# A change to a kernel

A Trainium2 kernel in Tile for eight cores. Each change is traced through the code before it is run; then its result is given, and at the end why.

## The reference

~~~python
import math
import jax
import jax.numpy as jnp
from jax import lax
import numpy as np
D_MODEL = 1024
BATCH = 1
SEQ = 1024
DEPTH = 1
D_INNER = 2 * D_MODEL
D_ATTN = D_INNER // 2
D_SSM = D_INNER - D_ATTN
SB_HEAD_DIM = 64
SB_HEADS = D_ATTN // SB_HEAD_DIM
SSM_HEAD_DIM = 64
SSM_HEADS = D_SSM // SSM_HEAD_DIM
SSM_GROUPS = 2
SSM_STATE = 128
CONV_WIDTH = 4
SSD_CHUNK = 128
Q_BLOCK = 128
NORM_EPS = 1e-6
D_XBC = D_SSM + 2 * SSM_GROUPS * SSM_STATE
D_PROJ = 4 * D_ATTN + D_XBC + SSM_HEADS + D_SSM
DT_MIN = 1e-3
DT_MAX = 1e-1
kernel_name = "hybrid_stickbreak_ssd_layer"
def rms_norm(x, gain):
    xf = x.astype(jnp.float32)
    y = xf * lax.rsqrt(jnp.mean(xf * xf, axis=-1, keepdims=True) + NORM_EPS)
    return (y * gain.astype(jnp.float32)).astype(x.dtype)
def stick_breaking_attention(q, k, v):
    seq = q.shape[1]
    scale = q.shape[-1] ** -0.5
    outs = []
    for blk in range(seq // Q_BLOCK):
        start = blk * Q_BLOCK
        end = start + Q_BLOCK
        z = jnp.einsum("bqhd,bkhd->bhqk", q[:, start:end], k[:, :end]).astype(jnp.float32) * scale
        t_idx = start + jnp.arange(Q_BLOCK)[:, None]
        s_idx = jnp.arange(end)[None, :]
        mask = s_idx < t_idx
        log_beta = jax.nn.log_sigmoid(z)
        log_one_minus = jnp.where(mask, jax.nn.log_sigmoid(-z), 0.0)
        tail = lax.cumsum(log_one_minus, axis=3, reverse=True) - log_one_minus
        weights = jnp.exp(jnp.where(mask, log_beta + tail, -jnp.inf))
        outs.append(jnp.einsum("bhqk,bkhd->bqhd", weights.astype(v.dtype), v[:, :end]))
    return jnp.concatenate(outs, axis=1)
def causal_depthwise_conv(u, w, b):
    ch = u.shape[-1]
    y = lax.conv_general_dilated(
        u, w[:, None, :].astype(u.dtype), window_strides=(1,),
        padding=[(CONV_WIDTH - 1, 0)], dimension_numbers=("NWC", "WIO", "NWC"),
        feature_group_count=ch)
    return y + b.astype(u.dtype)
def ssd_scan(xs, dt, a, b_in, c_in, d_skip):
    bsz, seq, nh, hp = xs.shape
    ng, ns = b_in.shape[-2:]
    hpg = nh // ng
    nc = seq // SSD_CHUNK
    cl = SSD_CHUNK
    xf = xs.astype(jnp.float32)
    xdt = (xf * dt[..., None]).reshape(bsz, nc, cl, ng, hpg, hp)
    bc = b_in.astype(jnp.float32).reshape(bsz, nc, cl, ng, ns)
    cc = c_in.astype(jnp.float32).reshape(bsz, nc, cl, ng, ns)
    log_decay = (dt * a).reshape(bsz, nc, cl, ng, hpg).transpose(0, 1, 3, 4, 2)
    a_cum = jnp.cumsum(log_decay, axis=-1)
    causal = jnp.tril(jnp.ones((cl, cl), dtype=bool))
    seg = a_cum[..., :, None] - a_cum[..., None, :]
    decay = jnp.exp(jnp.where(causal, seg, -jnp.inf))
    cb = jnp.einsum("bclgn,bcsgn->bcgls", cc, bc)
    y_diag = jnp.einsum("bcgrls,bcsgrp->bclgrp", cb[:, :, :, None] * decay, xdt)
    decay_to_end = jnp.exp(a_cum[..., -1:] - a_cum)
    chunk_states = jnp.einsum("bclgn,bcgrl,bclgrp->bcgrpn", bc, decay_to_end, xdt)
    chunk_decay = jnp.exp(a_cum[..., -1])
    def step(h, inp):
        st, dec = inp
        return h * dec[..., None, None] + st, h
    h0 = jnp.zeros((bsz, ng, hpg, hp, ns), jnp.float32)
    _, prev = lax.scan(step, h0, (jnp.moveaxis(chunk_states, 1, 0), jnp.moveaxis(chunk_decay, 1, 0)))
    prev = jnp.moveaxis(prev, 0, 1)
    y_off = jnp.einsum("bclgn,bcgrpn,bcgrl->bclgrp", cc, prev, jnp.exp(a_cum))
    y = (y_diag + y_off).reshape(bsz, seq, nh, hp)
    return y + xf * d_skip.astype(jnp.float32)[:, None]
def setup_float32(seed: int = 0) -> dict:
    key = jax.random.key(0)
    ks = jax.random.split(key, 16)
    f = jnp.float32
    nrm = jax.random.normal
    x = nrm(ks[0], (BATCH, SEQ, D_MODEL), f)
    c = nrm(ks[1], (BATCH, D_MODEL), f)
    w_ada = nrm(ks[2], (DEPTH, D_MODEL, 3 * D_MODEL), f) * D_MODEL ** -0.5
    b_ada = 0.02 * nrm(ks[3], (DEPTH, 3 * D_MODEL), f)
    norm_in_gain = 1.0 + 0.1 * nrm(ks[4], (DEPTH, D_MODEL), f)
    w_in = nrm(ks[5], (DEPTH, D_MODEL, D_PROJ), f) * D_MODEL ** -0.5
    conv_w = nrm(ks[6], (DEPTH, CONV_WIDTH, D_XBC), f) * CONV_WIDTH ** -0.5
    conv_b = 0.02 * nrm(ks[7], (DEPTH, D_XBC), f)
    dt0 = jnp.exp(jax.random.uniform(ks[8], (DEPTH, SSM_HEADS), f, math.log(DT_MIN), math.log(DT_MAX)))
    dt_bias = dt0 + jnp.log(-jnp.expm1(-dt0))
    a_log = jnp.log(jax.random.uniform(ks[9], (DEPTH, SSM_HEADS), f, 1.0, 16.0))
    d_skip = 1.0 + 0.1 * nrm(ks[10], (DEPTH, SSM_HEADS), f)
    sb_norm_gain = 1.0 + 0.1 * nrm(ks[11], (DEPTH, D_ATTN), f)
    ssm_norm_gain = 1.0 + 0.1 * nrm(ks[12], (DEPTH, D_SSM), f)
    w_out = nrm(ks[13], (DEPTH, D_INNER, D_MODEL), f) * D_INNER ** -0.5
    norm_f_gain = 1.0 + 0.1 * nrm(ks[14], (D_MODEL,), f)
    return {"x": x, "c": c, "w_ada": w_ada, "b_ada": b_ada, "norm_in_gain": norm_in_gain,
            "w_in": w_in, "conv_w": conv_w, "conv_b": conv_b, "dt_bias": dt_bias,
            "a_log": a_log, "d_skip": d_skip, "sb_norm_gain": sb_norm_gain,
            "ssm_norm_gain": ssm_norm_gain, "w_out": w_out, "norm_f_gain": norm_f_gain}
def reference_float32(x, c, w_ada, b_ada, norm_in_gain, w_in, conv_w, conv_b, dt_bias, a_log,
              d_skip, sb_norm_gain, ssm_norm_gain, w_out, norm_f_gain):
    bsz, seq, _ = x.shape
    splits = [D_ATTN, 2 * D_ATTN, 3 * D_ATTN, 4 * D_ATTN, 4 * D_ATTN + D_XBC,
              4 * D_ATTN + D_XBC + SSM_HEADS]
    c_act = jax.nn.silu(c)
    for layer in range(DEPTH):
        mod = c_act @ w_ada[layer] + b_ada[layer]
        shift, scale, gate = jnp.split(mod, 3, axis=-1)
        h = rms_norm(x, norm_in_gain[layer]) * (1.0 + scale[:, None, :]) + shift[:, None, :]
        proj = h @ w_in[layer]
        q, k, v, z_attn, xbc, dt_raw, z_ssm = jnp.split(proj, splits, axis=-1)
        o = stick_breaking_attention(
            q.reshape(bsz, seq, SB_HEADS, SB_HEAD_DIM),
            k.reshape(bsz, seq, SB_HEADS, SB_HEAD_DIM),
            v.reshape(bsz, seq, SB_HEADS, SB_HEAD_DIM)).reshape(bsz, seq, D_ATTN)
        y_attn = rms_norm(o, sb_norm_gain[layer]) * jax.nn.silu(z_attn)
        xbc = jax.nn.silu(causal_depthwise_conv(xbc, conv_w[layer], conv_b[layer]))
        xs, b_ssm, c_ssm = jnp.split(xbc, [D_SSM, D_SSM + SSM_GROUPS * SSM_STATE], axis=-1)
        dt = jax.nn.softplus((dt_raw + dt_bias[layer]).astype(jnp.float32))
        a = -jnp.exp(a_log[layer].astype(jnp.float32))
        y = ssd_scan(xs.reshape(bsz, seq, SSM_HEADS, SSM_HEAD_DIM), dt, a,
                     b_ssm.reshape(bsz, seq, SSM_GROUPS, SSM_STATE),
                     c_ssm.reshape(bsz, seq, SSM_GROUPS, SSM_STATE), d_skip[layer])
        y = y.reshape(bsz, seq, D_SSM).astype(x.dtype)
        y_ssm = rms_norm(y * jax.nn.silu(z_ssm), ssm_norm_gain[layer])
        mixed = jnp.concatenate([y_attn, y_ssm], axis=-1) @ w_out[layer]
        x = x + gate[:, None, :] * mixed
    return rms_norm(x, norm_f_gain)
_drawn_inputs = setup_float32
def setup_float32(seed=0):
    import zlib
    import numpy as np
    out = dict(_drawn_inputs(seed))
    spreads = {}
    factors = {'conv_b': 7.982, 'd_skip': 4.35}
    for name, (base, spread) in spreads.items():
        noise = np.random.default_rng([zlib.crc32(name.encode()), seed]).standard_normal(out[name].shape)
        drawn = base * np.exp(spread * noise) if base else spread * noise
        out[name] = jnp.asarray(drawn.astype(out[name].dtype))
    for name, factor in factors.items():
        out[name] = (out[name] * factor).astype(out[name].dtype)
    return out
def setup_inputs():
    return {k: jnp.asarray(v).astype(jnp.bfloat16) for k, v in setup_float32(0).items()}
def reference(**inputs):
    out = reference_float32(**{k: v.astype(jnp.float32) for k, v in inputs.items()})
    return jax.tree.map(lambda v: v.astype(jnp.bfloat16), out)
~~~

## The kernel

This version passes the check below. Parts that the changes do not touch are left out, as marked.

~~~python
from concourse import mybir, bass
BF = mybir.dt.bfloat16
F = mybir.dt.float32
ACT = mybir.ActivationFunctionType
OP = mybir.AluOpType
G = [list(range(8))]
NEG = -30000.0
EPS = 1e-6
PIECES = ((0, 512), (512, 256), (768, 256))
def input_shard_spec():
    ax = ("core_a", "core_b", "hbm")
    return {
# ... lines 13 to 20 left out
def kernel(tc, ins, outs):
# ... lines 22 to 24 left out
    with tc.sbuf_pool(name="const", bufs=1) as cp, tc.sbuf_pool(name="work", bufs=2) as wp, \
            tc.psum_pool(name="zps", bufs=2) as zp, tc.psum_pool(name="mps", bufs=2) as mp, \
            tc.psum_pool(name="ops", bufs=1) as op_:
        def mm_bank(name="mm"):
            return mp.tile([128, 512], F, name=name, tag="mm")
        def T(shape, dt, name):
            return cp.tile(shape, dt, name=name)
        def load(eng, t, src):
            eng.dma_start(out=t, in_=src)
        region = tc.manual_schedule()
        region.__enter__()
        ag = T([128, 8, 3], F, "ag")
# ... lines 37 to 49 stand in the diff
        load(nc.sync, bada[:], ins["b_ada"][:, :])
        vec1 = T([8, 128], BF, "vec1")
        load(nc.sync, vec1[:], ins["norm_in_gain"][0, :].rearrange("(k p) -> k p", p=128))
        w_r = w_in[0, :, :].rearrange("(k p) n -> p k n", p=128)
        W = {}
        def loadw(name, off, width=128, tile_=None, lo=0):
            t = tile_ or T([128, 8, width], BF, "w" + name)
            load(nc.sync, t[:, :, lo:lo + width], w_r[:, :, bass.ds(off, width)])
            W[name] = t
# ... lines 59 to 69 stand in the diff
        prev = T([128, 8, 128], BF, "prev")
        kaug = [T([128, 8, 128], BF, f"kaug{h}") for h in range(2)]
# ... lines 72 to 82 stand in the diff
        def sel(name, in0, steps, shape=(128, 128), dtype=BF):
            t = T(list(shape), dtype, name)
            nc.gpsimd.memset(t[:], in0)
            for cmp, fill, base, cm, pat in steps:
# ... lines 87 to 89 left out
        ident = sel("ident", 0.0, [(OP.not_equal, 1.0, 0, 1, -1)])
        mhalf = T([128, 8], F, "mhalf")
# ... lines 92 to 94 left out
        def rest_consts():
            for h in range(2):
                for odd in range(2):
                    b = 64 * (1 - h) + 32 * odd
                    t = kaug[h][b:b + 32, :, :]
                    nc.gpsimd.affine_select(out=t, in_=t, compare_op=OP.is_gt, fill=0.0, base=odd,
                                            pattern=[[-1, 8], [0, 128]], channel_multiplier=2)
# ... lines 102 to 108 left out
        blk = T([128, 5, 32], BF, "blk")
# ... lines 110 to 115 left out
        vt = T([128, 32], F, "vt")
        gA = T([128, 8], F, "gA")
        cact = T([128, 8], BF, "cact")
        aexp = T([128, 2], F, "aexp")
        agf = ag[:].rearrange("p r f -> p (r f)")
        shift = agf[:, 0:8]
        def square(t, on_act):
            junk = wp.tile([128, 1024], BF, name="junk", tag="junk")
            if on_act:
                nc.scalar.activation(out=junk[:], in_=xt[t][:], func=ACT.Square, accum_out=ssq[:, t:t + 1])
            else:
                nc.vector.scalar_tensor_tensor(out=junk[:], in0=xt[t][:], scalar=1.0, in1=xt[t][:], op0=OP.mult,
                                               op1=OP.mult, accum_out=ssq[:, t:t + 1])
        def scale(t):
            nc.vector.tensor_scalar(out=xt[t][:], in0=xt[t][:], scalar1=rstd[:, t:t + 1], scalar2=None, op0=OP.mult)
        def root(t):
# ... lines 132 to 145 stand in the diff
        scale(1)
        root(3)
# ... lines 148 to 170 stand in the diff
                nc.tensor.matmul(mps[:, j:j + 1], lhsT=wada[:, k, j * 128:(j + 1) * 128], rhs=cact[:, k:k + 1],
# ... lines 172 to 233 stand in the diff
        def zs_half(half):
            ps = proj_cm("zs", half)
# ... lines 236 to 256 stand in the diff
        nc.vector.tensor_copy(out=hbc[:], in_=hT[:, :, bass.ds((pv % 4) * 256, 260)])
# ... lines 258 to 275 stand in the diff
        coll_a.__exit__(None, None, None)
# ... lines 277 to 283 stand in the diff
        for pc, (t0, n) in enumerate(PIECES):
            m = n // 8
            g = 128 // m
            geo[pc] = (t0, n, m, g, 1024 // g)
        xown, gfin, gate2 = {}, {}, {}
        def out_operands():
            for pc in range(3):
                t0, n, m, g, cw = geo[pc]
# ... lines 292 to 304 left out
        gate = xt[1]
        pair = {}
        def make_gate():
            nc.vector.tensor_copy(out=gbf[:], in_=agf[:, 16:24])
            for hf in range(2):
                gps = mm_bank()
                for i in range(4):
# ... lines 312 to 322 stand in the diff
                g2 = T([128, cw], BF, f"gate2_{m}")
# ... lines 324 to 345 stand in the diff
        ld = T([128, 8, 2], F, "ld")
        ldf = ld[:].rearrange("p c h -> p (c h)")
        dtb = T([128, 8, 2], F, "dtb")
        dt = T([128, 8, 2], F, "dt")
        nacum = T([128, 16], F, "nacum")
        hi32 = T([128, 128], BF, "hi32")
        acs = T([128, 48], F, "acs")
        exps = T([128, 48], F, "exps")
        ea = exps[:, 0:16]
        dsk = T([128, 1], F, "dsk")
        gah = T([128, 1], F, "gah")
        tza = xt[0]
        def prep_x():
            xps = mp.tile([128, 8, 128], BF, name="xps", tag="mm")
            for cidx in range(8):
                nc.tensor.transpose(xps[:, cidx, :], xsc[:, cidx * 128:(cidx + 1) * 128], ident[:])
            nc.vector.tensor_tensor(out=xdt[:].rearrange("p c h d -> p (c h) d"), in0=xps[:].rearrange("p c (h d) -> p (c h) d", h=2),
                                    in1=dt[:].rearrange("p c h -> p (c h)").unsqueeze(2).to_broadcast([128, 16, 64]), op=OP.mult)
        def prep_b():
            nc.vector.tensor_copy(out=bcg[:].rearrange("p r a f -> p r (a f)"), in_=bcr[:, bass.ds(pvg * 4, 4), :])
            bps = mp.tile([128, 8, 128], BF, name="bps", tag="mm")
            for cidx in range(8):
                nc.tensor.transpose(bps[:, cidx, :], BC(0, cidx), ident[:])
            nc.vector.tensor_copy(out=btok[:], in_=bps[:])
        def prep_a():
            aps = mm_bank()
            for i, m in enumerate((triu, strict, allones)):
                for p in range(2):
# ... lines 374 to 391 stand in the diff
                dst = kaug[h][64 * h:64 * h + 64, half * 4:half * 4 + 4, :].rearrange("p j s -> p (j s)")
                nc.vector.tensor_copy(out=dst, in_=ps[64 * h:64 * h + 64, :])
        def za_half(half):
            ps = proj_cm("za", half)
            nc.vector.tensor_copy(out=gz["za"][:, half * 512:(half + 1) * 512], in_=ps[:])
        def gate_za():
            nc.scalar.activation(out=tza[:], in_=gz["za"][:], func=ACT.Tanh, scale=0.5)
            nc.vector.scalar_tensor_tensor(out=gz["za"][:], in0=tza[:], scalar=1.0, in1=gz["za"][:], op0=OP.add, op1=OP.mult)
        def lo_of(t0, j):
            return max(0, j * 128 - t0)
        sp1 = T([128, 8, 2, 512], BF, "sp1")
        sp = [[xt[4 + j][:].rearrange("p (h t) -> p h t", h=2) for j in range(4)], [sp1[:, j, :, :] for j in range(8)]]
        def scores(t0, n, j, z, last):
            lo = lo_of(t0, j)
            diag = j * 128 >= t0
            for h in range(2):
                nc.tensor.matmul(z[:, h, lo:n], lhsT=kaug[h][:, j, :], rhs=qaug[h][:, t0 + lo:t0 + n],
                                 start=True, stop=(last and not diag))
                if diag:
                    nc.tensor.matmul(z[:, h, lo:lo + 128], lhsT=ident[:], rhs=negmask[:], start=False, stop=last)
        def pass1(qt, j):
            lo = lo_of(qt * 512, j)
# ... lines 414 to 441 stand in the diff
                nc.tensor.matmul(abv[:, a, :], lhsT=selc[:, col:col + 1].to_broadcast([128, 128]), rhs=acT[:], start=False, stop=(a == 3))
            for i in range(2):
                cidx = 2 * p + i
                nc.tensor.matmul(cbv[:, i, :], lhsT=BC(0, cidx), rhs=BC(1, cidx), start=True, stop=True)
                nc.tensor.matmul(cbv[:, 2 + i, :], lhsT=btok[:, cidx, :], rhs=xdte[:, cidx, :, :].rearrange("p h d -> p (h d)"),
                                 start=True, stop=True)
            dec = wp.tile([128, 4, 128], BF, name="dec", tag="dec")
# ... lines 449 to 454 left out
            for i in range(2):
# ... lines 456 to 459 left out
                for h in range(2):
                    stp = cbv[:, 2 + i, h * 64:(h + 1) * 64]
                    if cidx == 0:
                        nc.vector.tensor_copy(out=nxt[:, h, :], in_=stp)
                    else:
                        nc.vector.scalar_tensor_tensor(out=nxt[:, h, :], in0=hst[cidx % 2][:, h, :],
# ... lines 466 to 473 stand in the diff
                for h in range(2):
                    nc.tensor.matmul(yps[:, 0, i, h * 64:(h + 1) * 64], lhsT=Mt[p][:, 2 * i + h, :], rhs=xdt[:, cidx, h, :], start=True, stop=True)
            ytmp = wp.tile([128, 4, 64], F, name="ytmp", tag="ytmp")
            ytok = wp.tile([128, 256], BF, name="ytok", tag="ytok")
            nc.vector.tensor_tensor(out=ytmp[:], in0=yps[:, 1, :, :].rearrange("p c (h d) -> p (c h) d", h=2),
                                    in1=ea[:, 4 * p:4 * p + 4].unsqueeze(2).to_broadcast([128, 4, 64]), op=OP.mult)
            nc.vector.tensor_tensor(out=ytok[:], in0=yps[:, 0, :, :].rearrange("p c d -> p (c d)"),
                                    in1=ytmp[:].rearrange("p a d -> p (a d)"), op=OP.add)
            ytoks[p] = ytok
        def ssd_c(p):
            ytp = mp.tile([128, 256], BF, name="ytp", tag="mm")
            for i in range(2):
                nc.tensor.transpose(ytp[:, i * 128:(i + 1) * 128], ytoks[p][:, i * 128:(i + 1) * 128], ident[:])
            sl = slice(p * 256, (p + 1) * 256)
            ysk = wp.tile([128, 256], BF, name="ysk", tag="ysk")
            nc.vector.scalar_tensor_tensor(out=ysk[:], in0=xsc[:, sl], scalar=dsk[:, 0:1], in1=ytp[:], op0=OP.mult, op1=OP.add)
            yz = gz["zs"]
            nc.vector.tensor_tensor(out=yz[:, sl], in0=ysk[:], in1=yz[:, sl], op=OP.mult)
            pc = max(0, p - 1)
# ... lines 493 to 502 stand in the diff
            t0, n, m, g, cw = geo[pc]
            stp = mm_bank()
            for i in range(8):
                for d in range(g):
                    nc.tensor.matmul(stp[d * m:(d + 1) * m, i:i + 1], lhsT=sq[:, i * m:(i + 1) * m], rhs=ones1[:], start=True, stop=True,
                                     tile_position=(0, d * m))
            nc.vector.tensor_copy(out=pay[:, :, m], in_=stp[:, 0:8])
            nc.vector.tensor_tensor(out=pay[:, :, m + 1], in0=stp[:, 0:8], in1=pay[:, :, m], op=OP.subtract)
# ... lines 511 to 519 left out
        def ssd_send(pc):
            stats(pc, sqs[pc], pays[pc])
            a2a(recs[pc], pays[pc])
        gats = {pc: hT[:, :, 4 + t0:4 + t0 + geo[pc][4]] for pc, (t0, n) in enumerate(PIECES)}
        def attend(pc, work):
# ... lines 525 to 534 left out
            for j in range(0, top + 1):
                lo = lo_of(t0, j)
# ... lines 537 to 541 left out
                nc.scalar.activation(out=w[:, :, lo:n], in_=z[:, :, lo:n], func=ACT.Exp)
# ... lines 543 to 545 left out
                    av(pend)
                pend = (j, w, lo)
            av(pend)
# ... lines 549 to 559 stand in the diff
        acc = [T([128, geo[pc][4]], F, f"acc{pc}") for pc in range(3)]
        fin = T([128, 3], F, "fin")
        fsum = T([128, 3], F, "fsum")
        rf = T([128, 3], F, "rf")
        ob = [T([128, geo[pc][4]], BF, f"ob{pc}") for pc in range(3)]
        def half_proj(pc, rec, kb, col):
            t0, n, m, g, cw = geo[pc]
# ... lines 567 to 570 left out
            ps = mm_bank()
# ... lines 572 to 576 left out
        def ssm_proj(pc):
            ps, r, m, cw = half_proj(pc, recs[pc], 8, pc)
            nc.vector.scalar_tensor_tensor(out=acc[pc][:], in0=ps[:, 0:cw], scalar=r, in1=gate2[m][:], op0=OP.mult, op1=OP.mult)
            nc.vector.tensor_tensor(out=acc[pc][:], in0=acc[pc][:], in1=xown[pc][:], op=OP.add)
        def attn_proj(pc):
            ps, r, m, cw = half_proj(pc, reca[pc], 0, 3 + pc)
            nc.vector.scalar_tensor_tensor(out=acc[pc][:], in0=ps[:, 0:cw], scalar=r, in1=acc[pc][:], op0=OP.mult, op1=OP.add)
            junk2 = wp.tile([128, 512], BF, name="junk2", tag="sq")
            nc.scalar.activation(out=junk2[:, 0:cw], in_=acc[pc][:], func=ACT.Square, accum_out=fin[:, pc:pc + 1])
        def finish_a(pc):
            m = geo[pc][2]
            c1 = slice(pc, pc + 1)
            fp = mm_bank()
            nc.tensor.matmul(fp[:, 0:1], lhsT=pair[m][:].rearrange("p g m -> p (g m)"), rhs=fin[:, c1], start=True, stop=True)
            nc.vector.tensor_scalar(out=fsum[:, c1], in0=fp[:, 0:1], scalar1=1.0 / 1024, scalar2=EPS, op0=OP.mult, op1=OP.add)
            nc.gpsimd.tensor_tensor(out=rf[:, c1], in0=fsum[:, c1], in1=mhalf[:, 0:1], op=OP.pow)
        def finish_b(pc):
            t0, n, m, g, cw = geo[pc]
            nc.vector.scalar_tensor_tensor(out=ob[pc][:], in0=acc[pc][:], scalar=rf[:, pc:pc + 1], in1=gfin[m][:], op0=OP.mult, op1=OP.mult)
            gat = gats[pc]
            r = box["free"].pop()
            inc = box["cc"].remote_dma_broadcast_einops(gat, ob[pc][:], remote_sem=r, repeat="R p f -> S p R f")
# ... lines 599 to 667 stand in the diff
        finish_b(2)
        box["c"].__exit__(None, None, None)
        region.__exit__(None, None, None)
~~~

## The check

Each version is built for the chip and then run in the instruction-level simulator with its race detector on. The run must end, and the outputs must be finite and agree with the reference within bounds. A version can fail by a data race, a semaphore race, a deadlock, NaN or inf, wrong values, a read of memory that it has not written, or a refusal by the build. The simulator fills memory that was never written with NaN and refuses most reads of bytes that still belong to an earlier tile. Tile gives a tile its slot at its first write; tiles of one tag take their slots in the order in which the code first writes them, while other ready work may be reordered; a deadlock over slots is found when the kernel is built.

## Change 1, to the kernel above

~~~diff
--- before.py
+++ after.py
@@ -37,13 +37,13 @@
         bcr = T([128, 8, 512], BF, "bcr")
         coll_a = tc.collective(replica_groups=G, shared_outs=[ag[:], bcr[:]], sems=2)
         cca = coll_a.__enter__()
+        c_sb = T([128, 8], BF, "c_sb")
+        load(nc.scalar, c_sb[:], ins["c"][0, :].rearrange("(p k) -> p k", k=8))
+        hv = T([128, 3, 2], BF, "hv")
+        load(nc.scalar, hv[:, 1, :], ins["a_log"][0, :].partition_broadcast(128))
         xt = [T([128, 1024], BF, f"x{t}") for t in range(8)]
         for t in range(4):
             load(nc.sync, xt[t][:], x[0, t * 128:(t + 1) * 128, :])
-        c_sb = T([128, 8], BF, "c_sb")
-        load(nc.sync, c_sb[:], ins["c"][0, :].rearrange("(p k) -> p k", k=8))
-        hv = T([128, 3, 2], BF, "hv")
-        load(nc.sync, hv[:, 1, :], ins["a_log"][0, :].partition_broadcast(128))
         wada = T([128, 8, 384], BF, "wada")
         load(nc.sync, wada[:], ins["w_ada"][0, :, :].rearrange("(p k) n -> p k n", k=8))
         bada = T([1, 384], BF, "bada")
@@ -59,11 +59,16 @@
         ps_ = nc.sync.partition_id()
         psg = ps_ // 4
         loadw("xs", ps_ * 128 + 4096)
+        loadw("zs", ps_ * 128 + 5648)
+        vec = T([32, 128], BF, "vec")
+        nc.vector.memset(vec[:], 0.0)
+        for i, o in enumerate((ps_ * 128, psg * 128 + 1024, psg * 128 + 1280)):
+            load(nc.sync, vec[4 * i:4 * i + 4, :], ins["conv_w"][0, :, bass.ds(o, 128)])
+            load(nc.sync, vec[12 + i:13 + i, :], ins["conv_b"][:, bass.ds(o, 128)])
         def memv(t, v=0.0):
             nc.vector.memset(t, v)
         hT = T([128, 8, 1028], BF, "hT")
         raw = T([128, 1028], BF, "raw")
-        vec = T([32, 128], BF, "vec")
         vz = T([128, 8, 256], BF, "vz")
         ldd = T([128, 2, 48], BF, "ldd")
         acT = T([128, 128], BF, "acT")
@@ -72,11 +77,9 @@
         qaug = [T([128, 1024], BF, f"qaug{h}") for h in range(2)]
         memv(hT[:, :, 0:4])
         memv(raw[:, 0:4])
-        memv(vec[:])
-        for h in range(2):
-            b0 = 64 * (1 - h)
-            memv(kaug[h][b0:b0 + 64, :, :], -1.0)
-            memv(qaug[h][b0:b0 + 64, :])
+        memv(qaug[0][64:128, :])
+        memv(kaug[0][64:128, :, :], -1.0)
+        memv(kaug[1][0:64, :, :], -1.0)
         memv(ldd[:])
         memv(acT[:])
         memv(prev[:, 0, :])
@@ -132,14 +135,13 @@
             ms = wp.tile([128, 1], F, name="ms", tag="ms")
             nc.vector.tensor_scalar(out=ms[:], in0=ssq[:, t:t + 1], scalar1=1.0 / 1024, scalar2=EPS, op0=OP.mult, op1=OP.add)
             nc.gpsimd.tensor_tensor(out=rstd[:, t:t + 1], in0=ms[:], in1=mhalf[:, 0:1], op=OP.pow)
-        nc.scalar.activation(out=aexp[:, 0:1], in_=mhalf[:, 0:1], func=ACT.Exp)
-        square(0, True)
+        nc.scalar.activation(out=aexp[:], in_=hv[:, 1, :], func=ACT.Exp)
+        nc.scalar.activation(out=cact[:], in_=c_sb[:], func=ACT.Silu)
+        square(0, False)
         square(1, True)
-        nc.scalar.activation(out=aexp[:], in_=hv[:, 1, :], func=ACT.Exp)
-        square(2, True)
-        nc.scalar.activation(out=cact[:], in_=c_sb[:], func=ACT.Silu)
         root(0)
-        square(3, False)
+        square(2, False)
+        square(3, True)
         root(1)
         scale(0)
         root(2)
@@ -148,23 +150,26 @@
         scale(2)
         scale(3)
         tps = {}
-        def transposes(half, hk):
-            tp = zp.tile([128, 4, 512], BF, name="tp", tag="z")
+        def transposes(half):
+            tp = [zp.tile([128, 4, 512], BF, name="tp", tag="z") for _ in range(2)]
             for t in range(4):
-                for kk in range(4):
-                    k = hk * 4 + kk
-                    nc.tensor.transpose(tp[:, kk, t * 128:(t + 1) * 128], xt[half * 4 + t][:, k * 128:(k + 1) * 128], ident[:])
-            tps[half, hk] = tp
-        def modulate(half, hk):
-            for kk in range(4):
-                k = hk * 4 + kk
+                for k in range(8):
+                    nc.tensor.transpose(tp[k // 4][:, k % 4, t * 128:(t + 1) * 128], xt[half * 4 + t][:, k * 128:(k + 1) * 128], ident[:])
+            tps[half] = tp
+        KORD = (0, 2, 1, 3, 4, 6, 5, 7)
+        def modulate(half):
+            for k in KORD:
                 dst = hT[:, k, 4 + half * 512:4 + (half + 1) * 512]
-                src = tps[half, hk][:, kk, :]
-                if k % 2 == 0 or k == 7:
+                src = tps[half][k // 4][:, k % 4, :]
+                if (k // 2) % 2 == 0:
                     nc.vector.tensor_scalar(out=dst, in0=src, scalar1=gA[:, k:k + 1], scalar2=shift[:, k:k + 1],
                                             op0=OP.mult, op1=OP.add)
                 else:
                     nc.scalar.activation(out=dst, in_=src, func=ACT.Identity, scale=gA[:, k:k + 1], bias=shift[:, k:k + 1])
+        warm = op_.tile([128, 512], F, name="warm", tag="o")
+        for _ in range(14):
+            nc.tensor.matmul(warm[:], lhsT=kaug[0][64:128, 0, :], rhs=qaug[0][64:128, 0:512], start=True, stop=True)
+        transposes(0)
         mps = mm_bank()
         for j in range(3):
             for k in range(8):
@@ -172,62 +177,54 @@
                                  start=(k == 0), stop=False)
             nc.tensor.matmul(mps[:, j:j + 1], lhsT=bada[0:1, j * 128:(j + 1) * 128], rhs=ones1[0:1, 0:1],
                              start=False, stop=True)
-        ngp = mp.tile([128, 8], BF, name="ngp", tag="mm")
-        nc.tensor.transpose(ngp[:], vec1[:], ident[0:8, 0:8])
-        transposes(0, 0)
-        transposes(0, 1)
         nc.vector.tensor_copy(out=mod[:], in_=mps[:, 0:3])
         nc.vector.tensor_copy(out=xt[4][:, 0:3], in_=mod[:])
         inc = cca.remote_dma_broadcast_einops(ag[:], mod[:], remote_sem=cca.sems[0], repeat="R p f -> S p R f")
         cca.wait_inc(cca.sems[0], inc, acquire=[ag[:]])
-        rest_consts()
-        for t in (4, 5):
+        nc.gpsimd.memset(qaug[1][0:64, :], 0.0)
+        nc.gpsimd.memset(vz[:], 0.0)
+        ngp = mp.tile([128, 8], BF, name="ngp", tag="mm")
+        nc.tensor.transpose(ngp[:], vec1[:], ident[0:8, 0:8])
+        for t in range(4, 8):
             load(nc.sync, xt[t][:], x[0, t * 128:(t + 1) * 128, :])
-        loadw("zs", ps_ * 128 + 5648)
-        for t in (6, 7):
-            load(nc.sync, xt[t][:], x[0, t * 128:(t + 1) * 128, :])
-        loadw("B", psg * 128 + 5120)
-        loadw("C", psg * 128 + 5376)
-        for i, o in enumerate((ps_ * 128, psg * 128 + 1024, psg * 128 + 1280)):
-            load(nc.sync, vec[4 * i:4 * i + 4, :], ins["conv_w"][0, :, bass.ds(o, 128)])
-            load(nc.sync, vec[12 + i:13 + i, :], ins["conv_b"][:, bass.ds(o, 128)])
-        load(nc.sync, vec[15:16, :], ins["sb_norm_gain"][:, :])
-        load(nc.sync, vec[16:17, :], ins["ssm_norm_gain"][:, :])
         wv = T([128, 8, 130], BF, "wv")
         loadw("v", ps_ * 128 + 2048, 128, wv)
         loadw("dt", ps_ * 2 + 5632, 2, wv, 128)
+        loadw("B", psg * 128 + 5120)
+        loadw("C", psg * 128 + 5376)
         loadw("q", ps_ * 128)
+        loadw("k", ps_ * 128 + 1024)
+        vec2 = T([2, 128], BF, "vec2")
         for i, n in ((0, "dt_bias"), (2, "d_skip")):
             load(nc.sync, hv[:, i, :], ins[n][0, :].partition_broadcast(128))
-        loadw("k", ps_ * 128 + 1024)
         loadw("za", ps_ * 128 + 3072)
+        load(nc.sync, vec2[0:1, :], ins["sb_norm_gain"][:, :])
+        load(nc.sync, vec2[1:2, :], ins["ssm_norm_gain"][:, :])
         ngT = T([128, 8], F, "ngT")
         nc.vector.tensor_copy(out=ngT[:], in_=ngp[:])
         nc.vector.scalar_tensor_tensor(out=gA[:], in0=agf[:, 8:16], scalar=1.0, in1=ngT[:], op0=OP.add, op1=OP.mult)
-        modulate(0, 0)
-        modulate(0, 1)
-        memv(vz[:])
-        square(4, True)
+        modulate(0)
+        vps = mp.tile([128, 32], BF, name="vps", tag="mm")
+        nc.tensor.transpose(vps[:], vec[:], ident[0:32, 0:32])
+        square(4, False)
         square(5, True)
-        square(6, True)
         root(4)
+        nc.vector.tensor_copy(out=vt[:], in_=vps[:])
+        square(6, False)
         root(5)
         scale(4)
-        square(7, False)
         root(6)
         scale(5)
-        root(7)
-        scale(6)
-        scale(7)
         def hs(k, half):
             return hT[:, k, 4 + half * 512:4 + (half + 1) * 512]
         def proj_cm(name, half):
             ps = mm_bank()
-            for k in range(8):
-                nc.tensor.matmul(ps[:], lhsT=W[name][:, k, :], rhs=hs(k, half), start=(k == 0), stop=(k == 7))
+            for i, k in enumerate(KORD):
+                nc.tensor.matmul(ps[:], lhsT=W[name][:, k, :], rhs=hs(k, half), start=(i == 0), stop=(i == 7))
             return ps
         xsc = T([128, 1024], BF, "xsc")
         gz = {n: T([128, 1024], BF, "g" + n) for n in ("zs", "za")}
+        dg = T([128, 12, 128], BF, "dg")
         def xs_half(half):
             ps = proj_cm("xs", half)
             nc.scalar.copy(out=raw[:, 4 + half * 512:516 + half * 512], in_=ps[:])
@@ -236,21 +233,38 @@
             nc.scalar.activation(out=gz["zs"][:, half * 512:(half + 1) * 512], in_=ps[:], func=ACT.Silu)
         def conv(dst, src, b, bias):
             n = dst.shape[-1]
-            nc.vector.tensor_scalar(out=dst, in0=src[:, 1:1 + n], scalar1=vt[:, b:b + 1], scalar2=vt[:, bias:bias + 1],
-                                    op0=OP.mult, op1=OP.add)
-            for tap in range(1, 4):
-                nc.vector.scalar_tensor_tensor(out=dst, in0=src[:, 1 + tap:1 + tap + n], scalar=vt[:, b + tap:b + tap + 1],
-                                               in1=dst, op0=OP.mult, op1=OP.add)
+            ps = mm_bank()
+            for tap in range(4):
+                nc.tensor.matmul(ps[:, 0:n], lhsT=dg[:, b + tap, :], rhs=src[:, 1 + tap:1 + tap + n], start=(tap == 0), stop=(tap == 3))
+            nc.scalar.activation(out=dst, in_=ps[:, 0:n], func=ACT.Silu, bias=vt[:, bias:bias + 1])
         def conv_xs(half):
             conv(xsc[:, half * 512:(half + 1) * 512], raw[:, half * 512:half * 512 + 516], 0, 12)
         xs_half(0)
+        square(7, True)
+        root(7)
+        scale(6)
+        scale(7)
+        rest_consts()
         zs_half(0)
-        for hk in range(2):
-            transposes(1, hk)
-            modulate(1, hk)
-        vps = mp.tile([128, 32], BF, name="vps", tag="mm")
-        nc.tensor.transpose(vps[:], vec[:], ident[0:32, 0:32])
-        nc.vector.tensor_copy(out=vt[:], in_=vps[:])
+        for i in range(12):
+            nc.vector.tensor_scalar(out=dg[:, i, :], in0=ident[:], scalar1=vt[:, i:i + 1], scalar2=None, op0=OP.mult)
+        transposes(1)
+        modulate(1)
+        conv_xs(0)
+        vzv = vz[:].rearrange("p t (b d) -> p t b d", b=4)
+        dtr = T([128, 8, 2], F, "dtr")
+        def do_v(t0, n):
+            ps = mm_bank()
+            for i in range(n):
+                t = t0 + i
+                for k in range(8):
+                    nc.tensor.matmul(ps[:, i * 130:i * 130 + 130], lhsT=hT[:, k, 4 + t * 128:4 + (t + 1) * 128], rhs=wv[:, k, :],
+                                     start=(k == 0), stop=(k == 7))
+            pv_ = ps[:, 0:n * 130].rearrange("p (t c) -> p t c", c=130)
+            for h in range(2):
+                nc.vector.tensor_copy(out=vzv[:, t0:t0 + n, 3 * h, :], in_=pv_[:, :, h * 64:h * 64 + 64])
+            nc.vector.tensor_copy(out=dtr[:, t0:t0 + n, :], in_=pv_[:, :, 128:130])
+        do_v(0, 3)
         pv = nc.vector.partition_id()
         pvg = pv // 4
         hbc = T([128, 8, 260], BF, "hbc")
@@ -258,18 +272,16 @@
         bcu = T([128, 2, 260], BF, "bcu")
         bcv = T([128, 2, 256], BF, "bcv")
         bcg = T([128, 4, 2, 256], BF, "bcg")
-        conv_xs(0)
         xs_half(1)
-        ps = [mm_bank(), mm_bank()]
+        zs_half(1)
         for i, n in enumerate(("B", "C")):
+            bp = mm_bank()
             for k in range(8):
-                nc.tensor.matmul(ps[i][:, 0:260], lhsT=W[n][:, k, :], rhs=hbc[:, k, :], start=(k == 0), stop=(k == 7))
-            nc.scalar.copy(out=bcu[:, i, :], in_=ps[i][:, 0:260])
+                nc.tensor.matmul(bp[:, 0:260], lhsT=W[n][:, k, :], rhs=hbc[:, k, :], start=(k == 0), stop=(k == 7))
+            nc.vector.tensor_copy(out=bcu[:, i, :], in_=bp[:, 0:260])
+        conv_xs(1)
         for i in range(2):
             conv(bcv[:, i, :], bcu[:, i, :], 4 + 4 * i, 13 + i)
-        conv_xs(1)
-        zs_half(1)
-        nc.scalar.activation(out=bcv[:], in_=bcv[:], func=ACT.Silu)
         inc = cca.remote_dma_broadcast_einops(bcr[:], bcv[:].rearrange("p a f -> p (a f)"), remote_sem=cca.sems[1],
                                               repeat="R p f -> S p R f")
         cca.wait_inc(cca.sems[1], inc, acquire=[bcr[:]])
@@ -277,7 +289,7 @@
         wout = T([128, 16, 1024], BF, "wout")
         wo_src = ins["w_out"][0, :, :].rearrange("(k p) n -> p k n", p=128)
         for i in range(4):
-            nc.scalar.copy(out=wout[:, i * 4, 0:1], in_=bcv[:, 0, 0:1])
+            nc.vector.tensor_copy(out=wout[:, i * 4, 0:1], in_=bcv[:, 1, 0:1])
         for i in range(4):
             load(nc.sync, wout[:, i * 4:(i + 1) * 4, :], wo_src[:, i * 4:(i + 1) * 4, :])
         geo = {}
@@ -312,11 +324,21 @@
                     k = hf * 4 + i
                     nc.tensor.matmul(gps[:, i * 128:(i + 1) * 128], lhsT=gbf[:, k:k + 1].to_broadcast([128, 128]), rhs=ident[:],
                                      start=True, stop=True)
-                nc.scalar.copy(out=gate[:, hf * 512:(hf + 1) * 512], in_=gps[:])
-        def fold_gate():
-            for i in range(8):
+                nc.vector.tensor_copy(out=gate[:, hf * 512:(hf + 1) * 512], in_=gps[:])
+        def fold_gate(lo, hi):
+            for i in range(lo, hi):
                 nc.gpsimd.tensor_tensor(out=wout[:, i, :], in0=wout[:, i, :], in1=gate[:], op=OP.mult)
         def make_pairs():
+            for m in (64, 32):
+                g = 128 // m
+                e = T([128, m], F, f"pe{m}")
+                nc.vector.tensor_tensor(out=e[:], in0=ident[:, 0:m], in1=ident[:, m:2 * m], op=OP.add)
+                for gi in range(2, g):
+                    nc.vector.tensor_tensor(out=e[:], in0=e[:], in1=ident[:, gi * m:(gi + 1) * m], op=OP.add)
+                pr = T([128, g, m], F, f"pair{m}")
+                nc.vector.tensor_copy(out=pr[:], in_=e[:].unsqueeze(1).to_broadcast([128, g, m]))
+                pair[m] = pr
+        def make_gate2():
             for m in (64, 32):
                 g = 128 // m
                 cw = 1024 // g
@@ -324,22 +346,6 @@
                 gate2[m] = g2
                 for gi in range(g):
                     nc.vector.tensor_copy(out=g2[gi * m:(gi + 1) * m, :], in_=gate[gi * m:(gi + 1) * m, gi * cw:(gi + 1) * cw])
-                e = T([128, m], F, f"pe{m}")
-                nc.vector.tensor_tensor(out=e[:], in0=ident[:, 0:m], in1=ident[:, m:2 * m], op=OP.add)
-                for gi in range(2, g):
-                    nc.vector.tensor_tensor(out=e[:], in0=e[:], in1=ident[:, gi * m:(gi + 1) * m], op=OP.add)
-                pr = T([128, g, m], F, f"pair{m}")
-                nc.vector.tensor_copy(out=pr[:], in_=e[:].unsqueeze(1).to_broadcast([128, g, m]))
-                pair[m] = pr
-        vzv = vz[:].rearrange("p t (b d) -> p t b d", b=4)
-        dtr = T([128, 8, 2], F, "dtr")
-        def do_v(t):
-            ps = mm_bank()
-            for k in range(8):
-                nc.tensor.matmul(ps[:, 0:130], lhsT=hT[:, k, 4 + t * 128:4 + (t + 1) * 128], rhs=wv[:, k, :],
-                                 start=(k == 0), stop=(k == 7))
-            nc.scalar.copy(out=vzv[:, t, 0::3, :], in_=ps[:, 0:128].rearrange("p (h d) -> p h d", h=2))
-            nc.scalar.copy(out=dtr[:, t, :], in_=ps[:, 128:130])
         btok = T([128, 8, 128], BF, "btok")
         xdt = T([128, 8, 2, 64], BF, "xdt")
         xdte = T([128, 8, 2, 64], BF, "xdte")
@@ -374,18 +380,21 @@
                     nc.tensor.matmul(aps[:, i * 16:i * 16 + 16], lhsT=m[:], rhs=ldd[:, p, 0:16], start=(p == 0), stop=(p == 1))
             for p in range(2):
                 nc.tensor.matmul(aps[0:48, 128:256], lhsT=ldd[:, p, :], rhs=triu[:], start=(p == 0), stop=(p == 1))
-            nc.scalar.activation(out=exps[:], in_=aps[:, 0:48], func=ACT.Exp)
+            nc.vector.tensor_copy(out=acs[:], in_=aps[:, 0:48])
             nc.vector.tensor_scalar(out=nacum[:], in0=aps[:, 0:16], scalar1=-1.0, scalar2=None, op0=OP.mult)
             nc.vector.tensor_copy(out=acT[0:32, :], in_=aps[0:32, 128:256])
             nc.vector.tensor_copy(out=hi32[32:48, :], in_=aps[32:48, 128:256])
             nc.vector.tensor_tensor(out=acT[32:48, :], in0=aps[32:48, 128:256], in1=hi32[32:48, :], op=OP.subtract)
+        def prep_e():
+            nc.scalar.activation(out=exps[:], in_=acs[:], func=ACT.Exp)
             nc.vector.tensor_tensor(out=xdte[:].rearrange("p c h d -> p (c h) d"), in0=xdt[:].rearrange("p c h d -> p (c h) d"),
                                     in1=exps[:, 16:32].unsqueeze(2).to_broadcast([128, 16, 64]), op=OP.mult)
         def do_q(half):
             sl = slice(half * 512, (half + 1) * 512)
             ps = proj_cm("q", half)
             for h in range(2):
-                nc.scalar.mul(out=qaug[h][64 * h:64 * h + 64, sl], in_=ps[64 * h:64 * h + 64, :], mul=0.125)
+                nc.vector.tensor_scalar(out=qaug[h][64 * h:64 * h + 64, sl], in0=ps[64 * h:64 * h + 64, :], scalar1=0.125,
+                                        scalar2=None, op0=OP.mult)
         def do_k(half):
             ps = proj_cm("k", half)
             for h in range(2):
@@ -414,28 +423,30 @@
             z = zp.tile([128, 2, 512], F, name="z", tag="z")
             scores(qt * 512, 512, j, z, True)
             nc.scalar.activation(out=sp[qt][j][:, :, lo:512], in_=z[:, :, lo:512], func=ACT.Softplus)
-        def block_sums(qt):
-            s = mm_bank()
-            for j in range(4 * qt + 4):
-                lo = lo_of(qt * 512, j)
-                last = j >= 4 * qt + 2
-                for h in range(2):
-                    b = 64 * (1 - h) + 32 * (j % 2)
-                    if qt == 0 and j == 1:
-                        nc.tensor.matmul(s[b:b + 32, :], lhsT=blk[:, 4, :], rhs=sp[qt][0][:, h, :], start=True, stop=False,
-                                         tile_position=(0, b))
-                    nc.tensor.matmul(s[b:b + 32, lo:512], lhsT=blk[:, j // 2, :], rhs=sp[qt][j][:, h, lo:512],
-                                     start=(j == 0 or (j == 1 and qt == 1)), stop=last, tile_position=(0, b))
-            sl = slice(qt * 512, (qt + 1) * 512)
-            nc.vector.tensor_copy(out=qaug[0][64:128, sl], in_=s[64:128, :])
-            nc.scalar.copy(out=qaug[1][0:64, sl], in_=s[0:64, :])
+        sbank = {}
+        def sums(qt, j):
+            if j == 0:
+                sbank[qt] = op_.tile([128, 512], F, name="s", tag="o" if qt else "y")
+            s = sbank[qt]
+            lo = lo_of(qt * 512, j)
+            last = j >= 4 * qt + 2
+            for h in range(2):
+                b = 64 * (1 - h) + 32 * (j % 2)
+                if qt == 0 and j == 1:
+                    nc.tensor.matmul(s[b:b + 32, :], lhsT=blk[:, 4, :], rhs=sp[qt][0][:, h, :], start=True, stop=False,
+                                     tile_position=(0, b))
+                nc.tensor.matmul(s[b:b + 32, lo:512], lhsT=blk[:, j // 2, :], rhs=sp[qt][j][:, h, lo:512],
+                                 start=(j == 0 or (j == 1 and qt == 1)), stop=last, tile_position=(0, b))
+            if j == 4 * qt + 3:
+                sl = slice(qt * 512, (qt + 1) * 512)
+                nc.vector.tensor_copy(out=qaug[0][64:128, sl], in_=s[64:128, :])
+                nc.vector.tensor_copy(out=qaug[1][0:64, sl], in_=s[0:64, :])
         hst = [T([128, 2, 64], F, f"hs{i}") for i in range(2)]
         Mt, ytoks, sqs = {}, {}, {}
         pays, recs, paya, reca = ([T([128, 8, geo[pc][2] + 2], BF, f"{n}{pc}") for pc in range(3)] for n in ("pays", "recs", "paya", "reca"))
         def ssd_a(p):
-            zt = zp.tile([128, 2, 512], F, name="zt", tag="z")
-            abv = zt[:, 0, :].rearrange("p (a l) -> p a l", a=4)
-            cbv = zt[:, 1, :].rearrange("p (a l) -> p a l", a=4)
+            abv = mm_bank()[:].rearrange("p (a l) -> p a l", a=4)
+            cbv = mm_bank()[:].rearrange("p (a l) -> p a l", a=4)
             nc.tensor.matmul(abv, lhsT=ident[:], rhs=negmask2[:].unsqueeze(1).to_broadcast([128, 4, 128]), start=True, stop=False)
             for a in range(4):
                 col = 4 * p + a
@@ -466,8 +477,8 @@
                                                        scalar=exps[:, 32 + cidx * 2 + h:33 + cidx * 2 + h],
                                                        in1=stp, op0=OP.mult, op1=OP.add)
                 nc.vector.tensor_copy(out=prev[:, cidx + 1, :], in_=nxt[:].rearrange("p h d -> p (h d)"))
-        def ssd_b(p):
-            yps = op_.tile([128, 2, 2, 128], F, name="yps", tag="y" if p % 2 else "o")
+        def ssd_b(p, tag):
+            yps = op_.tile([128, 2, 2, 128], F, name="yps", tag=tag)
             for i in range(2):
                 cidx = 2 * p + i
                 nc.tensor.matmul(yps[:, 1, i, :], lhsT=BC(1, cidx), rhs=prev[:, cidx, :], start=True, stop=True)
@@ -493,10 +504,10 @@
             m = geo[pc][2]
             r0, nr = (p * 4, 4) if p < 2 else (0, 8)
             nc.vector.tensor_scalar(out=pays[pc][:, r0:r0 + nr, 0:m], in0=yz[:, sl].rearrange("p (r f) -> p r f", r=nr),
-                                    scalar1=vt[:, 16:17], scalar2=None, op0=OP.mult)
+                                    scalar1=vt2[:, 1:2], scalar2=None, op0=OP.mult)
             if p:
                 t0, n = PIECES[pc]
-                sq = wp.tile([128, 512], BF, name="sq", tag="sq")
+                sq = wp.tile([128, 512], BF, name="sq", tag="sqs", bufs=3)
                 nc.vector.tensor_tensor(out=sq[:, 0:n], in0=yz[:, t0:t0 + n], in1=yz[:, t0:t0 + n], op=OP.mult)
                 sqs[pc] = sq
         def stats(pc, sq, pay):
@@ -549,11 +560,11 @@
             nc.vector.scalar_tensor_tensor(out=paya[pc][:, :, 0:m], in0=ops[:, 0:n].rearrange("p (r f) -> p r f", r=8),
                                            scalar=gah[:, 0:1], in1=gz["za"][:, t0:t0 + n].rearrange("p (r f) -> p r f", r=8),
                                            op0=OP.mult, op1=OP.mult)
-            sqa = wp.tile([128, 512], BF, name="sqa", tag="sq")
+            sqa = wp.tile([128, 512], BF, name="sqa", tag="sqa")
             nc.scalar.activation(out=sqa[:, 0:n], in_=ops[:, 0:n], func=ACT.Square)
-            sqs[pc] = sqa
+            sqs['a', pc] = sqa
         def attn_send(pc):
-            stats(pc, sqs[pc], paya[pc])
+            stats(pc, sqs['a', pc], paya[pc])
             a2a(reca[pc], paya[pc])
         tot = T([128, 6], F, "tot")
         rs = T([128, 6], F, "rs")
@@ -599,69 +610,72 @@
             box["cc"].wait_inc(r, inc, acquire=[gat])
             for gi in range(g):
                 dst = out[0, t0:t0 + n, gi * cw:(gi + 1) * cw].rearrange("(r i) c -> i r c", i=m)
-                eng = nc.sync if gi % 2 == 0 else nc.scalar
-                eng.dma_start(out=dst, in_=gat[gi * m:(gi + 1) * m, :, :])
-        for t in range(8):
-            do_v(t)
-            if t == 4:
-                make_gate()
-        nc.scalar.activation(out=xsc[:], in_=xsc[:], func=ACT.Silu)
+                nc.sync.dma_start(out=dst, in_=gat[gi * m:(gi + 1) * m, :, :])
+        do_v(3, 3)
+        do_v(6, 2)
         nc.vector.tensor_tensor(out=dtb[:], in0=dtr[:], in1=hv[:, 0:1, :].to_broadcast([128, 8, 2]), op=OP.add)
         nc.scalar.activation(out=dt[:], in_=dtb[:], func=ACT.Softplus)
+        do_q(0)
+        make_gate()
+        do_k(0)
+        vt2 = T([128, 2], F, "vt2")
+        vps2 = mp.tile([128, 2], BF, name="vps2", tag="mm")
+        nc.tensor.transpose(vps2[:], vec2[:], ident[0:2, 0:2])
+        pass1(0, 0)
         nc.vector.scalar_tensor_tensor(out=ld[:], in0=dt[:], scalar=-1.0,
                                        in1=aexp[:].unsqueeze(1).to_broadcast([128, 8, 2]), op0=OP.mult, op1=OP.mult)
         for b in (0, 32):
             nc.vector.tensor_copy(out=ldd[:, 0, b:b + 16], in_=ldf)
         for b in (0, 32):
             nc.vector.tensor_tensor(out=ldd[:, 1, b:b + 16], in0=ldf, in1=ldd[:, 0, 0:16], op=OP.subtract)
-        fold_gate()
-        do_q(0)
-        prep_x()
-        prep_b()
-        prep_a()
-        do_k(0)
-        ssd_a(0)
-        do_q(1)
-        ssd_a(1)
-        do_k(1)
-        ssd_a(2)
-        make_pairs()
-        nc.vector.tensor_scalar(out=gah[:], in0=vt[:, 15:16], scalar1=0.5, scalar2=None, op0=OP.mult)
+        nc.vector.tensor_copy(out=vt2[:], in_=vps2[:])
+        nc.vector.tensor_scalar(out=gah[:], in0=vt2[:, 0:1], scalar1=0.5, scalar2=None, op0=OP.mult)
         for h in range(2):
             nc.vector.tensor_copy(out=dsk[h * 64:(h + 1) * 64, :], in_=hv[h * 64:(h + 1) * 64, 2, h:h + 1])
+        fold_gate(0, 4)
+        pass1(0, 1)
+        do_q(1)
+        pass1(0, 2)
+        sums(0, 0)
+        prep_a()
+        pass1(0, 3)
+        sums(0, 1)
+        prep_x()
+        pass1(1, 0)
+        sums(0, 2)
+        do_k(1)
+        pass1(1, 1)
+        sums(0, 3)
+        sums(1, 0)
         za_half(0)
-        ssd_a(3)
-        pass1(0, 0)
-        ssd_b(0)
-        pass1(0, 1)
+        pass1(1, 2)
+        sums(1, 1)
         za_half(1)
         open_b()
-        pass1(0, 2)
-        pass1(0, 3)
-        ssd_b(1)
-        ssd_c(0)
-        pass1(1, 0)
-        block_sums(0)
-        pass1(1, 1)
-        ssd_b(2)
-        ssd_c(1)
-        pass1(1, 2)
+        fold_gate(4, 8)
         pass1(1, 3)
-        ssd_send(0)
-        ssd_b(3)
-        ssd_c(2)
+        sums(1, 2)
         pass1(1, 4)
-        ssd_send(1)
-        ssd_c(3)
+        sums(1, 3)
+        prep_b()
         pass1(1, 5)
+        sums(1, 4)
+        make_pairs()
+        make_gate2()
         pass1(1, 6)
-        ssd_send(2)
+        sums(1, 5)
         pass1(1, 7)
-        block_sums(1)
-        attend(0, {0: [gate_za], 2: [lambda: ssm_proj(0)]})
-        attend(1, {0: [lambda: attn_send(0)], 2: [lambda: ssm_proj(1)], 4: [lambda: attn_proj(0)]})
-        attend(2, {0: [lambda: attn_send(1), lambda: finish_a(0)], 1: [lambda: finish_b(0)], 3: [lambda: ssm_proj(2)],
-                   4: [lambda: attn_proj(1)], 6: [lambda: finish_a(1)], 7: [lambda: finish_b(1)]})
+        sums(1, 6)
+        prep_e()
+        sums(1, 7)
+        L = lambda f, *a: (lambda: f(*a))
+        attend(0, {0: [L(ssd_a, 0)], 1: [L(ssd_a, 1)], 2: [gate_za, L(ssd_b, 0, "y"), L(ssd_a, 2)],
+                   3: [L(ssd_b, 1, "y"), L(ssd_c, 0)]})
+        attend(1, {0: [L(ssd_a, 3)], 1: [L(ssd_c, 1), L(ssd_b, 2, "o")], 2: [L(attn_send, 0)],
+                   3: [L(ssd_send, 0), L(ssd_b, 3, "o")], 4: [L(ssd_c, 2)], 5: [L(ssd_c, 3)]})
+        attend(2, {0: [L(ssd_send, 1)], 1: [L(attn_send, 1), L(ssd_send, 2)], 2: [L(ssm_proj, 0)], 3: [L(attn_proj, 0)],
+                   4: [L(ssm_proj, 1), L(finish_a, 0)], 5: [L(finish_b, 0), L(attn_proj, 1)], 6: [L(ssm_proj, 2), L(finish_a, 1)],
+                   7: [L(finish_b, 1)]})
         attn_send(2)
         attn_proj(2)
         finish_a(2)
~~~

### Trace

1. Hunks in order.
 - c and a_log loads move to the scalar queue.
 - `vec` gets its memset and conv loads early; `zs` weights load early.
 - Fills of `qaug`, `kaug` and `vz` are split between vector and gpsimd.
 - Squares change engine.
 - `transposes`/`modulate` take a whole half; a `warm` tile takes tag "o".
 - Loads are reordered; `vec2` is new.
 - `conv` becomes matmuls against `dg` plus Silu.
 - `do_v` packs up to three tiles in a bank.
 - `block_sums` becomes `sums`, on tags "y" and "o".
 - `ssd_a` leaves tag "z" for two "mm" banks; `ssd_b` gets a tag argument.
 - Gains move to `vt2`; the sq tags split; `prep_e` splits off.
 - The final sequence is rewritten.

2. PSUM total. "z" holds 4096 B per slot ([128,4,512] bf16 or [128,2,512] fp32), so two slots are 4 banks. "mm" has 2 banks, "o" and "y" one each: 8 in all. No new tag appears in PSUM.

3. Does `warm` read unwritten bytes? It reads `kaug[0][64:128, 0, :]` and `qaug[0][64:128, 0:512]`. `memv(qaug[0][64:128, :])` and `memv(kaug[0][64:128, :, :], -1.0)` write them earlier. K is 64 from partition 64, with N=512 in one bank. Each of the 14 matmuls uses start=True, and nothing reads the tile. `rest_consts` later rewrites kaug on gpsimd, a tracked write-after-read.

4. Are the augmented rows complete? qaug[0][64:128] and kaug both halves are vector fills; qaug[1][0:64] is `nc.gpsimd.memset`, long before pass1. `rest_consts` masks kaug[h] before the first `do_k`. `vz` is filled on gpsimd before the vector copies in `do_v`. The `kaug` fills with their masks, the fills with their readers in pass1, and the `vz` pair overlap in bytes, so Tile orders them; `rest_consts` and `do_k` write different partitions of `kaug[h]`.

5. `vec`: memset, then rows 0–3, 4–7, 8–11 and 12, 13, 14 by DMA; rows 15–31 stay zero. `vps` transposes 32 rows and `vt` is copied before `dg` reads vt[:, 0..11]. The two old gain rows now come from `vec2[0:1]` and `vec2[1:2]`, transposed with ident[0:2,0:2]; the printed readers are `gah` (vt2[:, 0:1]) and `pays` (vt2[:, 1:2]). Both follow the `vt2` copy.

6. Collision in `modulate`? One kk row is 1024 B, so kk 0,1 share a bank and 2,3 the next. `(k // 2) % 2 == 0` sends k=0,1,4,5 to VectorE and 2,3,6,7 to ScalarE, so each bank has one reader engine. KORD holds every k once, and `proj_cm` starts at i==0 and stops at i==7.

7. `conv`: dg[:, i, :] is ident times the tap, exact since conv_w is bf16. Half 0: src is raw[:, 0:516]; tap 0 reads 1..512 and tap 3 reads 4..515. Half 1 begins at 512. B and C use n=256 from the 260-wide `bcu`. Silu with the fp32 bias column replaces the separate Silu on `xsc` and `bcv`, and both of those are removed. Nothing is applied twice.

8. `do_v(0,3)` fills columns 0–129, 130–259, 260–389. Does the second start=True spoil the first? The Trainium skill's PSUM page says such a start clears bits over the bank, not data; group i has finished all eight k before group i+1 begins. Its t=0..2 lie in half 0; t 3–5 and 6–7 come after modulate(1). Output and input slices are both [128,n,64].

9. "mm" slots. `mps` is read by `mod` and `ngp` by `ngT` before a third tile needs a slot. `vps` is copied after square(4), before xs_half(0). `vps2` is written before pass1(0,0) and copied before do_q(1), with no mm tile between. `ssd_a` takes both slots; its readers are inside ssd_a, and the work lists call it with no other mm tile visibly open. Part of its body is left out.

10. `sums`. sbank[0] on "y" runs sums(0,0)..(0,3); sbank[1] on "o" runs sums(1,0)..(1,7), behind `warm`. Quadrant b for qt 0: j=0 start on the even one; j=1 starts the odd one by `blk[:, 4, :]`; j=2 and 3 stop. For qt 1, j=0 and j=1 start and j=6, 7 stop. Each quadrant has its own bits by the PSUM page. Matmuls in between go to other banks. The copy to qaug comes at j=3 or j=7, after pass1(0,3) and pass1(1,7), so pass1 still sees zero rows.

11. `sp[0][j]` is xt[4+j], written after transposes(1). do_k(1) precedes pass1(1,4); do_q(1) precedes pass1(1,0). `gate` in xt[1] and `tza` in xt[0] follow transposes(0).

12. `prep_a` writes `acs`; `prep_e` reads it after `prep_x` wrote xdt. ssd_a, the first reader of `exps` and `xdte` outside `prep_e`, comes in attend(0). `prep_b` precedes it as well.

13. Tags in attend: ssd_b(0) and (1) use "y" within attend(0); (2) and (3) use "o" within attend(1). Would `ops` hold the same bank? Its tag is in the left-out lines. It is consistent if attend(0) and (2) hold "o" and attend(1) "y". On that assumption each bank is free: sbank[0] and sbank[1] are copied, and attend(0)'s ops is read by `paya` and `sqa` before ssd_b(2).

14. Tile lifetimes in attend. ytok order is b0, b1, c0, c1, b2, b3, c2, c3: two live at most. "sqs" has three slots for pc 0, 1, 2. The key `('a', pc)` keeps attention squares apart from the SSM ones, needed because attn_send(0) now precedes ssd_send(0). sqa0 is used in attend(1) j=2, sqa1 in attend(2) j=1.

15. Work indices: tops are 3, 5, 7, so every key runs. ssd_c(0) and (1) precede ssd_send(0); ssd_c(3) precedes ssd_send(2). ssm_proj comes before attn_proj, finish_a and finish_b for each piece. `gate2`, `pair` and both fold_gate calls precede attend(0). `open_b` still follows za_half(1), the last hT projection, so remote writes into `gats` meet no local reader.

16. Semaphores: the sends keep their count and run alike on all cores; their acquisition lines are left out, and only the order changes. SBUF grows about 8 KiB; the printed large tiles sum under the limit.

17. No fault follows from the printed lines. The riskiest new access is ssd_b sharing "o" and "y" with `ops`; the explicit tags 0,1 on "y" and 2,3 on "o" fit an alternating `ops`, though the deciding line is unseen. Next is the packed `do_v` bank, closed by the finished groups. The forecast is a pass, with a slot deadlock as the residual risk.

Verdict before the run: it passes the check (chance of passing: 77 in 100).

### Result

The version passed the check.

## Why change 1 passed

A near version gave wrong values:

~~~text
AssertionError: relative error 3.730933e-01 > 2e-2
assert 0.37309325435428176 < 0.02
~~~

From that version to this one:

~~~diff
--- before.py
+++ after.py
@@ -508,5 +508,5 @@
             if p:
                 t0, n = PIECES[pc]
-                sq = wp.tile([128, 512], BF, name="sq", tag="sq")
+                sq = wp.tile([128, 512], BF, name="sq", tag="sqs", bufs=3)
                 nc.vector.tensor_tensor(out=sq[:, 0:n], in0=yz[:, t0:t0 + n], in1=yz[:, t0:t0 + n], op=OP.mult)
                 sqs[pc] = sq
@@ -561,9 +561,9 @@
                                            scalar=gah[:, 0:1], in1=gz["za"][:, t0:t0 + n].rearrange("p (r f) -> p r f", r=8),
                                            op0=OP.mult, op1=OP.mult)
-            sqa = wp.tile([128, 512], BF, name="sqa", tag="sq")
+            sqa = wp.tile([128, 512], BF, name="sqa", tag="sqa")
             nc.scalar.activation(out=sqa[:, 0:n], in_=ops[:, 0:n], func=ACT.Square)
-            sqs[pc] = sqa
+            sqs['a', pc] = sqa
         def attn_send(pc):
-            stats(pc, sqs[pc], paya[pc])
+            stats(pc, sqs['a', pc], paya[pc])
             a2a(reca[pc], paya[pc])
         tot = T([128, 6], F, "tot")
~~~

The easiest break is a Python name. `ssd_c(p)` stores SSM squares under `sqs[pc]` with `pc = max(0, p - 1)`, and the end of `attend(pc)` stores attention squares. The line that keeps them apart is `sqs['a', pc] = sqa`, read by `stats(pc, sqs['a', pc], paya[pc])`.

The near version uses `sqs[pc]` for both. `attend(0)` ends by storing its squares in `sqs[0]`; `ssd_c(1)` in `attend(1)` at key 1 replaces them; `attn_send(0)` at key 2 then sends SSM statistics. In the other direction, `ssd_c(2)` fills `sqs[1]`, the end of `attend(1)` replaces it, and `ssd_send(1)` sends attention statistics. The remaining four sends still find their own tile. Wrong but finite sums of squares reach the norms, which fits `relative error 3.730933e-01 > 2e-2`.

The rule comes from the code: a dictionary entry names the last tile stored. Tile orders accesses to the tile that was named and cannot see that another was meant. The old order was safe: `ssd_send(0)` to `ssd_send(2)` all ran before `attend(0)`, and each `attn_send` followed its own store. The tag split separates slots; its effect without the key change is not run.

On a chip. No chip run of this version is shown, and a pass in the simulator leaves that open.

The trace in hindsight. Step 14 decided it: the separate key closes the real risk. Its reason is false: "needed because attn_send(0) now precedes ssd_send(0)". The need comes from `ssd_c(1)` storing between the end of `attend(0)` and `attn_send(0)`; swapping the two sends would leave `attn_send(0)` wrong. The step also missed the second collision, `sqs[1]`, overwritten by `attend(1)` before `ssd_send(1)`.

Step 16's growth recounts as 3072 + 256 + 8 + 5120 = 8456 bytes, as stated. Step 13 assumed the tag of `ops`, and step 9 relied on an `ssd_a` body partly left out. The pass settles for this build that no slot deadlock arises; it does not reveal the tag.

To carry over. When a change interleaves two phases that ran one after the other, list every store and read of each shared Python dictionary key in the new call order, and check that each read still gets its own phase's tile.
